# A change to a kernel

A Trainium2 kernel in raw Bass. Each change is traced through the code before it is run; then its result is given, and at the end why.

## The inputs

From the reference program:

~~~python
D_MODEL = 1024
BATCH = 1
SEQ = 256
DEPTH = 2
GRID_W = 64
CTX_LEN = 256
EPS = 1e-6
N_BRANCH = 4
MIX_W = D_MODEL // 4
ML_HEADS = 4
ML_W = MIX_W
ML_DH = ML_W // ML_HEADS
ML_CHUNK = 64
ML_CONV = 3
ML_STATE_COLS = 3 * ML_W + 4 * ML_HEADS
ML_COLS = ML_STATE_COLS + ML_W
GM_GROUPS = 4
GM_CHUNK = 128
GM_W = MIX_W
GM_DG = GM_W // GM_GROUPS
CV_W = MIX_W
CV_K = 31
FT_GROUPS = 4
FT_W = MIX_W
FT_DG = FT_W // FT_GROUPS
GM_OFF = ML_COLS
CV_OFF = GM_OFF + 2 * GM_W
FT_OFF = CV_OFF + 2 * CV_W
GATE_OFF = FT_OFF + FT_W
IN_COLS = GATE_OFF + N_BRANCH * D_MODEL
PEER_HEADS = 8
PEER_TOPK = 16
N_KEYS = 128
N_EXPERTS = N_KEYS * N_KEYS
PEER_DQ = 256
PEER_DK_HALF = PEER_DQ // 2
PEER_BLOCK = 128
N_MIXERS = 2
HEAD_DIM = 128
GDN_HEADS = D_MODEL // HEAD_DIM
GDN_CONV = 4
GDN_CHUNK = 64
NSA_Q_HEADS = D_MODEL // HEAD_DIM
NSA_KV_HEADS = NSA_Q_HEADS // 4
CMP_LEN = 32
CMP_STRIDE = 16
SLC_BLOCK = 64
SLC_TOPK = 16
WINDOW = 512
NSA_Q_BLOCK = 64
MEM_TOKENS = 256
MEM_HEADS = 4
def setup_inputs(seed=0):
    out = dict(first_inputs(seed))
    for name, value in second_inputs(seed + 1).items():
        if name != "x":
            out[name + "_2"] = value
    return out
def setup_inputs(seed=0):
    import zlib
    import numpy as np
    out = dict(_drawn_inputs(seed))
    spreads = {}
    factors = {'norm1_g': 4.612,
     'norm2_g': 4.021,
     'ml_conv_b': 46.9,
     'ml_norm_g': 8.0,
     'gm_ln_g': 8.0,
     'gm_ln_b': 8.0,
     'gm_b_s': 8.0,
     'cv_dw_b': 6.868,
     'cv_ln_g': 8.0,
     'cv_ln_b': 8.0,
     'rel_bias_2': 3.03,
     'norm_mix_w_2': 3.091,
     'norm_ffn_w_2': 2.884,
     'final_norm_w_2': 8.287,
     'mem_norm_w_2': 8.0,
     'gdn_norm_w_2': 5.701,
     'nsa_cmp_pos_k_2': 21.455,
     'nsa_cmp_pos_v_2': 23.211,
     'ffn_conv_b_2': 4.271}
    for name, (base, spread) in spreads.items():
        noise = np.random.default_rng([zlib.crc32(name.encode()), seed]).standard_normal(out[name].shape)
        drawn = base * np.exp(spread * noise) if base else spread * noise
        out[name] = jnp.asarray(drawn.astype(out[name].dtype))
    for name, factor in factors.items():
        out[name] = (out[name] * factor).astype(out[name].dtype)
    return out
~~~

## The kernel

This version passes the check below. Parts that the changes do not touch are left out, as marked.

~~~python
import numpy as np
from contextlib import ExitStack, contextmanager
import concourse.bass as bass
from concourse import mybir
F32 = mybir.dt.float32
U32 = mybir.dt.uint32
F32R = mybir.dt.float32r
ALU = mybir.AluOpType
ACT = mybir.ActivationFunctionType
AX = mybir.AxisListType
ds = bass.ds
P = 128
D = 1024
KD = D // P
# ... lines 15 to 20 left out
MIX = D // 4
# ... lines 22 to 43 left out
def stage(K, *names):
# ... lines 45 to 51 left out
        def _(pool):
            pool.sem_clear(range(retired[0].num, retired[-1].num + 1))
# ... lines 54 to 57 left out
class Chain:
    def __init__(self, engine, sem):
        self.engine, self.sem, self.count = engine, sem, 0
    def __call__(self, instruction):
        self.count += 1
        instruction.then_inc(self.sem, 1)
        self.engine.wait_ge(self.sem, self.count)
def load(K, *pairs, fill=()):
    with stage(K, "loaded") as (block, loaded):
        @block.sync
        def _(sp):
            for dst, src in pairs:
                sp.dma_start(dst, src).then_inc(loaded, 16)
            sp.wait_ge(loaded, 16 * len(pairs))
        @block.vector
        def _(dve):
            for dst, value in fill:
                dve.memset(dst, value)
def is_pair(acts):
    return type(acts) is tuple
# ... lines 78 to 91 left out
def project(K, weights, k_tiles, acts, jobs, width=256, ring=3, engine="scalar", lo_on="gpsimd", extra=(), buffers=None, ahead=0):
# ... lines 93 to 106 left out
    names = ["psum_ready", "psum_free", "step", "hi_ready", "lo_ready", "follow_step", "followed", "extra_in"] + [f"weights{r}" for r in range(ring)]
    K.uid += 1
    with ExitStack() as mem:
        held = buffers or Ring(K, mem, k_tiles, width, ring, split)
        wt, halves = held.wt, held.halves
        first = 1 if ahead and split else 0
        block, ready, free, step, hi_ready, lo_ready, follow_step, followed, extra_in, *loaded = mem.enter_context(stage(K, *names))
        def loads_of(n):
            return n // ring + (0 if n % ring < ahead else 1)
        @block.sync
        def _(sp):
            for n, (c0, cw, _b, _w, _e, _o) in enumerate(parts):
                if n < ahead:
# ... lines 120 to 133 left out
        def _(pe):
            for i, (n, o, w, t) in enumerate(items):
# ... lines 136 to 139 left out
                else:
                    if n >= ahead:
# ... lines 142 to 146 left out
                for k in range(k_tiles):
                    if t is None:
# ... lines 149 to 155 left out
        def split_hi(act, n):
            cw = parts[n][1]
            if n >= ahead:
# ... lines 159 to 162 left out
        def split_lo(dve, n):
            cw = parts[n][1]
            dve.wait_ge(hi_ready, n + 1 - first)
            dve.tensor_tensor(halves[1][:, n % 2, :, 0:cw], wt[:, n % ring, :, 0:cw],
                              halves[0][:, n % 2, :, 0:cw].bitcast(F32), ALU.subtract).then_inc(lo_ready, 1)
# ... lines 168 to 170 left out
        def follow_parts(dve):
            chain = Chain(dve, follow_step)
            if lo_on == "vector" and not first:
                split_lo(dve, 0)
            for n in range(len(parts)):
                if lo_on == "vector" and n + 1 < len(parts):
                    split_lo(dve, n + 1)
# ... lines 178 to 182 left out
        def split_lo_parts(pool):
            for n in range(first, len(parts)):
                split_lo(pool, n)
# ... lines 186 to 190 left out
        def program(split_part, evacuates):
            def run(eng):
                chain = Chain(eng, step) if evacuates else None
                if split and not first:
                    split_part(eng, 0)
                for n in range(len(parts)):
# ... lines 197 to 200 left out
                    for i in of_part[n]:
                        _n, o, w, t = items[i]
                        eng.wait_ge(ready, i + 1)
                        if i and engine == "vector":
                            eng.wait_ge(free, i)
                        if t is None:
# ... lines 207 to 216 left out
        block.scalar(program(split_hi, engine == "scalar"))
# ... lines 218 to 221 left out
        else:
            block.vector(program(split_lo, engine == "vector"))
def transpose(K, groups):
    nc = K.nc
    with stage(K, "turned", "free_even", "free_odd") as (block, turned, free_even, free_odd):
# ... lines 227 to 232 left out
        def _(pe):
            for i, (ins, out) in enumerate(groups):
                if i >= NB:
                    pe.wait_ge(frees[i % 2], i // 2 - 1)
                for j, a in enumerate(ins):
                    p = a.shape[0]
                    last = pe.transpose(bank(i)[:, j, :], a, K.ident[0:p, 0:p])
                last.then_inc(turned, 1)
        @block.scalar
        def _(act):
            for i in range(0, len(groups), 2):
                act.wait_ge(turned, i + 1)
                act.activation(groups[i][1], bank(i), ACT.Copy).then_inc(free_even, 1)
        @block.vector
        def _(dve):
            for i in range(1, len(groups), 2):
                dve.wait_ge(turned, i + 1)
                dve.tensor_copy(groups[i][1], bank(i)).then_inc(free_odd, 1)
def transpose_to_pair(K, groups, ahead=None):
    with stage(K, "turned", "hi_done", "lo_done", "first_in", "rest_in", "ahead_hi") as (block, turned, hi_done, lo_done, first_in, rest_in, ahead_hi):
# ... lines 253 to 256 left out
        def _(sp):
            if ahead:
                ahead.fetch(sp, first_in, rest_in)
                ahead.land(sp, first_in, rest_in)
        @block.tensor
        def _(pe):
            for i, (ins, out) in enumerate(groups):
                if i >= NB:
                    pe.wait_ge(lo_done, i - NB + 1)
                for j, a in enumerate(ins):
                    last = pe.transpose(bank(i)[:, j, :], a, K.ident[:, :])
                last.then_inc(turned, 1)
        @block.scalar
        def _(act):
            for i in range(len(groups)):
                act.wait_ge(turned, i + 1)
                act.activation(groups[i][1][0], bank(i), ACT.Copy).then_inc(hi_done, 1)
            if ahead:
                ahead.split_hi(act, first_in, ahead_hi)
        @block.vector
        def _(dve):
            for i in range(len(groups)):
                hi, lo = groups[i][1]
                dve.wait_ge(hi_done, i + 1)
                dve.tensor_tensor(lo, bank(i), hi.bitcast(F32), ALU.subtract).then_inc(lo_done, 1)
            if ahead:
                ahead.split_lo(dve, ahead_hi)
def rows_to_channels(K, rows, out, tiles, channels, ahead=None):
# ... lines 285 to 288 left out
            groups.append(([rows[:, t, (c + j) * P:(c + j + 1) * P] for j in range(n)],
                           both(out, slice(0, P), slice(c, c + n), slice(t * P, (t + 1) * P))))
    if is_pair(out):
        transpose_to_pair(K, groups, ahead)
    else:
        transpose(K, groups)
def inverse_root(K, values, add):
    with stage(K, "shifted", "rooted") as (block, shifted, rooted):
        @block.vector
        def _(dve):
            dve.tensor_scalar_add(values, values, add).then_inc(shifted, 1)
            dve.wait_ge(rooted, 1)
            dve.reciprocal(values, values)
        @block.scalar
        def _(act):
            act.wait_ge(shifted, 1)
            act.activation(values, values, ACT.Sqrt).then_inc(rooted, 1)
class Ahead:
    def __init__(self, tiles, hi=None, lo=None, raw=None):
        self.tiles, self.hi, self.lo, self.raw = tiles, hi, lo, raw
    def fetch(self, sp, first, rest):
        for i, tile in enumerate(self.tiles):
            for dst, src in tile:
                sp.dma_start(dst, src).then_inc(rest if i else first, 16)
    def land(self, sp, first, rest):
        sp.wait_ge(first, 16 * len(self.tiles[0]))
        if len(self.tiles) > 1:
            sp.wait_ge(rest, 16 * sum(len(tile) for tile in self.tiles[1:]))
# ... lines 317 to 325 stand in the diff
        self.ring = ring
        self.wt = mem.enter_context(K.nc.sbuf_tensor(f"wring{K.uid}", [P, ring, k_tiles, width], F32))
        self.halves = [mem.enter_context(K.nc.sbuf_tensor(f"w{h}{K.uid}", [P, 2, k_tiles, width], F32R)) for h in ("hi", "lo")] if split else None
    def ahead(self, weights, columns):
        tiles = [[(self.wt[:, n, :, 0:cw], weights[:, c0:c0 + cw].rearrange("(k p) n -> p k n", p=P))] for n, (c0, cw) in enumerate(columns)]
        if self.halves is None:
            return Ahead(tiles)
        cw = columns[0][1]
        return Ahead(tiles, self.halves[0][:, 0, :, 0:cw], self.halves[1][:, 0, :, 0:cw], self.wt[:, 0, :, 0:cw])
def norm(K, rows, tiles, gain_of, shift_of, out, chans=None, loads=(), prepare=None, ahead=None):
# ... lines 336 to 343 stand in the diff
        def _(sp):
            for dst, src in loads:
                sp.dma_start(dst, src).then_inc(loads_in, 16)
            if ahead:
                ahead.fetch(sp, first_in, rest_in)
            if loads:
                sp.wait_ge(loads_in, 16 * len(loads))
            if ahead:
                ahead.land(sp, first_in, rest_in)
        @block.scalar
        def _(act):
            for i, t in enumerate(tiles):
                if i:
                    act.wait_ge(squared, i)
                act.activation(K.junk[:, 0:D], rows[:, t, :], ACT.Square, scale=D ** -0.5, accum_out=ss[:, i:i + 1]).then_inc(squared, 1)
            act.wait_ge(eps_added, 1)
            act.activation(ss, ss, ACT.Sqrt).then_inc(rooted, 1)
            for g, (i, c) in enumerate(groups):
                if ahead and ahead.hi is not None and g == 2:
                    ahead.split_hi(act, first_in, ahead_hi)
                t = tiles[i]
                act.wait_ge(turned, g + 1)
                act.activation(chans[0][:, c:c + 4, t * P:(t + 1) * P], bank(g), ACT.Copy).then_inc(hi_done, 1)
        @block.vector
        def _(dve):
            chain = Chain(dve, step)
            if prepare:
                if loads:
                    dve.wait_ge(loads_in, 16 * len(loads))
                prepare(dve)
            dve.wait_ge(squared, n)
            dve.tensor_scalar_add(ss, ss, EPS).then_inc(eps_added, 1)
            dve.wait_ge(rooted, 1)
            chain(dve.reciprocal(ss, ss))
            if loads:
                dve.wait_ge(loads_in, 16 * len(loads))
            for i, t in enumerate(tiles):
                ins = dve.scalar_tensor_tensor(out=out[:, t, :], in0=rows[:, t, :], scalar=ss[:, i:i + 1], in1=gain_of(t), op0=ALU.mult, op1=ALU.mult)
                if shift_of:
                    chain(ins)
                    ins = dve.tensor_tensor(out[:, t, :], out[:, t, :], shift_of(t), ALU.add)
                ins.then_inc(scaled, 1)
            for g, (i, c) in enumerate(groups):
                t = tiles[i]
# ... lines 388 to 395 stand in the diff
                t = tiles[i]
                pe.wait_ge(scaled, i + 1)
                for j in range(4):
                    last = pe.transpose(bank(g)[:, j, :], out[:, t, (c + j) * P:(c + j + 1) * P], K.ident[:, :])
                last.then_inc(turned, 1)
def modulation(K, l, s_cols, mod, gain):
    gain_loads = [(gain[:, :], K.dram["norm1_g"][l:l + 1, :].broadcast_to([P, D]))]
    if l == 0:
        fresh_modulation(K, l, s_cols, mod, gain_loads)
        return []
    return [(mod[c][:, s, :], K.ada[l, s:s + 1, c * D:(c + 1) * D].broadcast_to([P, D])) for c in (1, 0) for s in range(2)] + gain_loads
def fresh_modulation(K, l, s_cols, mod, gain_loads):
    nc = K.nc
    w = K.dram["w_ada"][l]
    n_chunks = 6 * D // 512
    with nc.sbuf_tensor(f"ada_w{l}", [P, 2, KD, 512], F32) as wt, nc.sbuf_tensor(f"ada_b{l}", [2, 6 * D], F32) as ball, \
            nc.sbuf_tensor(f"ada_row{l}", [2, 2, 512], F32) as row:
        with stage(K, "w0", "w1", "bias_in", "gains_in", "row_ready", "row_sum", "row_stored", "mod_in") as \
                (block, w0, w1, bias_in, gains_in, row_ready, row_sum, row_stored, mod_in):
            loaded = (w0, w1)
            @block.sync
            def _(sp):
                for n in range(n_chunks):
                    if n >= 2:
                        sp.wait_ge(row_ready, n - 1)
                    sp.dma_start(wt[:, n % 2, :, :], w[:, n * 512:(n + 1) * 512].rearrange("(k p) n -> p k n", p=P))\
                      .then_inc(loaded[n % 2], 16)
                    if n == 0:
# ... lines 424 to 428 left out
            def _(pe):
                for n in range(n_chunks):
                    pe.wait_ge(loaded[n % 2], 16 * (n // 2 + 1))
                    if n >= 2:
                        pe.wait_ge(row_sum, n - 1)
                    for k in range(KD):
                        last = pe.matmul(K.ps[n % 2][0:2, :], s_cols[:, k, :], wt[:, n % 2, k, :], start=k == 0, stop=k == KD - 1)
                    last.then_inc(row_ready, 1)
            @block.vector
            def _(dve):
                dve.wait_ge(bias_in, 16)
                for n in range(n_chunks):
                    dve.wait_ge(row_ready, n + 1)
                    if n >= 2:
                        dve.wait_ge(row_stored, 16 * (n - 1))
                    dve.tensor_tensor(row[0:2, n % 2, :], K.ps[n % 2][0:2, :], ball[0:2, n * 512:(n + 1) * 512],
                                      ALU.add).then_inc(row_sum, 1)
# ... lines 446 to 460 left out
def mixers(K, l, hT, zTs, yT, shared, qk, vones, gates, osig, y, gm, ft, tiles, streams):
    nc = K.nc
    last_only = len(streams) == 1
    lo, n_t = tiles[0], len(tiles)
    t0 = lo * P
# ... lines 466 to 498 left out
    with ExitStack() as mem:
        def sb(name, shape, dt=F32, scope=mem):
            return scope.enter_context(nc.sbuf_tensor(f"mx_{name}{l}", shape, dt))
        raw = ExitStack()
        wt = sb("w", [P, ring, KD, 256], scope=raw)
        raw.close()
# ... lines 505 to 521 left out
        names = ["w_in0", "w_in1", "w_in2", "wb_in0", "wb_in1", "ml_in", "cv_in", "gm_in", "ft_in", "mask_in", "mod_in",
# ... lines 523 to 527 left out
                 "ft_timed", "ft_copied", "ft_done", "ft_out", "step"]
        with stage(K, *names) as \
                (block, w_in0, w_in1, w_in2, wb_in0, wb_in1, ml_in, cv_in, gm_in, ft_in, mask_in, mod_in,
# ... lines 531 to 535 left out
                 ft_timed, ft_copied, ft_done, ft_out, step):
# ... lines 537 to 585 left out
            def _(pool):
                for n in range(n_w):
                    pool.wait_ge(hi_ready, n + 1)
                    pool.tensor_tensor(w_lo[:, n % ring, :, :], wt[:, n % ring, :, :], w_hi[:, n % slots, :, :].bitcast(F32),
                                       ALU.subtract).then_inc(lo_ready, 1)
            @block.tensor
            def _(pe):
# ... lines 593 to 733 left out
                for i in range(halves_n):
# ... lines 735 to 757 left out
                    elif iteration(i) is not None:
# ... lines 759 to 765 left out
            def _(act):
# ... lines 767 to 772 left out
                def copy_conv():
                    act.wait_ge(cv_turned, 1)
                    for i in range(n_t // 2):
                        act.activation(cv_rows[:, lo + 2 * i:lo + 2 * i + 2, :], K.ps[4 + i][:, :].rearrange("p (t c) -> p t c", c=MIX), ACT.Copy).then_inc(cv_copied, 1)
# ... lines 777 to 817 left out
                for i in range(halves_n):
# ... lines 819 to 835 left out
                    elif iteration(i - 1) is not None:
                        weights_exp(iteration(i - 1))
                    elif i == sums_at + 2:
                        act.wait_ge(ml_stat, 1)
                        act.activation(ss[:, lo:4, :], ss[:, lo:4, :], ACT.Sqrt).then_inc(ml_root, 1)
# ... lines 841 to 848 left out
            def _(dve):
                chain = Chain(dve, step)
# ... lines 851 to 858 left out
                def normalise(which, src, gain_bias, normed):
                    chain(dve.reciprocal(mv[:, which, 0:n_t, 1], mv[:, which, 0:n_t, 1]))
                    for i, t in enumerate(tiles):
                        last = dve.tensor_scalar(src[:, t, :], src[:, t, :], mv[:, which, i, 0:1], mv[:, which, i, 1:2], ALU.subtract, ALU.mult)
# ... lines 863 to 868 left out
                def gate_rows():
# ... lines 870 to 880 left out
                    chain(dve.tensor_tensor(li_r[:, :, :], li_r[:, :, :], cum[:, :, :], ALU.subtract))
# ... lines 882 to 942 left out
                def collect(it):
                    h, d = divmod(it, 2)
                    dve.wait_ge(summed, it + 1)
                    o = K.ps[5][:, 0:260].rearrange("p (t c) -> p t c", c=65)[:, lo:4, :]
                    chain(dve.tensor_tensor(den[:, 0, lo:4], o[:, :, 64], gcol[:, d, lo:4, 1, h], ALU.max))
                    chain(dve.scalar_tensor_tensor(out=den[:, 1, lo:4], in0=o[:, :, 64], scalar=-1.0, in1=den[:, 0, lo:4], op0=ALU.mult, op1=ALU.max))
                    chain(dve.reciprocal(den[:, 1, lo:4], den[:, 1, lo:4]))
                    rd = den[:, 1, lo:4][:, :, None].broadcast_to([P, n_t, DH])
                    dst = hacc[:, lo:4, h * DH:(h + 1) * DH]
# ... lines 952 to 954 left out
                    else:
                        dve.tensor_tensor(tmp[:, lo:4, :], o[:, :, 0:64], rd, ALU.mult).then_inc(out_read, 1)
                        dve.wait_ge(out_read, it + 1)
                        chain(dve.tensor_tensor(dst, dst, tmp[:, lo:4, :], ALU.add))
                def memory_statistics():
                    chain(dve.tensor_tensor(sq[:, lo:4, :], hacc[:, lo:4, :], hacc[:, lo:4, :], ALU.mult))
                    chain(dve.tensor_reduce(ss[:, lo:4, :], sq[:, lo:4, :].rearrange("p t (h d) -> p t h d", h=4), AX.X, ALU.add))
                    dve.tensor_scalar(ss[:, lo:4, :], ss[:, lo:4, :], 1.0 / DH, EPS, ALU.mult, ALU.add).then_inc(ml_stat, 1)
                def memory_norm():
                    dve.wait_ge(ml_root, 1)
                    chain(dve.reciprocal(ss[:, lo:4, :], ss[:, lo:4, :]))
# ... lines 966 to 969 left out
                    chain(dve.tensor_tensor(hacc[:, lo:4, :], hacc[:, lo:4, :], ng[:, None, :].broadcast_to([P, n_t, MIX]), ALU.mult))
                    dve.tensor_tensor(hacc[:, lo:4, :], hacc[:, lo:4, :], osig[:, lo:4, :], ALU.mult).then_inc(ml_normed, 1)
# ... lines 972 to 977 left out
                dve.tensor_tensor(lf[:, :, :], lf[:, :, :], soft[:, :, :], ALU.subtract).then_inc(lf_done, 1)
# ... lines 979 to 991 left out
                for i in range(8, halves_n):
                    it = iteration(i)
                    if it is not None:
# ... lines 995 to 1011 left out
def add_scaled(K, x, scale_of):
    def evacuate(eng, chain, psum, c, t):
        w = psum.shape[1]
        if scale_of is None:
# ... lines 1016 to 1033 left out
class PeerRing:
    def __init__(self, K, mem, l, ring):
        self.ring, self.slots = ring, 3
        with K.nc.sbuf_tensor(f"pr_w{l}", [P, ring, KD, 256], F32) as raw:
            self.raw = raw
        self.lo = mem.enter_context(K.nc.sbuf_tensor(f"pr_wlo{l}", [P, ring, KD, 256], F32R))
        self.hi = mem.enter_context(K.nc.sbuf_tensor(f"pr_whi{l}", [P, self.slots, KD, 256], F32R))
    def ahead(self, tiles):
        return Ahead([[(self.raw[:, n, :, :], tiles[n])] for n in range(self.ring)], self.hi[:, 0, :, :], self.lo[:, 0, :, :], self.raw[:, 0, :, :])
def peer(K, l, hT, x, t0, held):
# ... lines 1044 to 1053 left out
    wt, w_lo, w_hi = held.raw, held.lo, held.hi
# ... lines 1055 to 1073 left out
    with ExitStack() as mem:
        def sb(name, shape, dt=F32, scope=mem):
            return scope.enter_context(nc.sbuf_tensor(f"pr_{name}{l}", shape, dt))
# ... lines 1077 to 1116 left out
        names = ["w_in0", "w_in1", "w_in2", "w_in3", "keys_in", "hi_ready", "lo_ready", "scored", "freed", "key_scored", "sc_copied", "topped",
                 "step", "shifted", "exped", "picked", "turned", "chosen", "hots_made", "paired", "copied",
                 "g_stored0", "g_stored1", "s_stored0", "s_stored1", "s_stored2", "ada_in0", "ada_in1", "row_ready", "row_copied",
                 "row_stored0", "row_stored1", "mod_in", "sg_in0", "sg_in1", "sg_in2", "v_lo", "mulled", "a_hi", "a_lo", "used", "outed", "scaled"]
        with stage(K, *names) as \
                (block, w_in0, w_in1, w_in2, w_in3, keys_in, hi_ready, lo_ready, scored, freed, key_scored, sc_copied, topped,
                 step, shifted, exped, picked, turned, chosen, hots_made, paired, copied,
                 g_stored0, g_stored1, s_stored0, s_stored1, s_stored2, ada_in0, ada_in1, row_ready, row_copied,
                 row_stored0, row_stored1, mod_in, sg_in0, sg_in1, sg_in2, v_lo, mulled, a_hi, a_lo, used, outed, scaled):
# ... lines 1126 to 1128 left out
            def _(sp):
# ... lines 1130 to 1165 left out
                for n in range(ring, first_v + lag - PH):
# ... lines 1167 to 1181 left out
                    if c is not None:
                        fetch_ada(c)
                    c = ada_after(m)
                    if c is not None:
# ... lines 1186 to 1200 left out
            def _(pool):
                def split_lo(n):
                    s = n % slots
                    pool.wait_ge(hi_ready, n)
                    pool.tensor_tensor(w_lo[:, n % ring, :, :], wt[:, n % ring, :, :], w_hi[:, s, :, :].bitcast(F32),
                                       ALU.subtract).then_inc(lo_ready, 1)
                for n in range(first_v):
                    if n + 1 < first_v:
                        split_lo(n + 1)
            @block.tensor
            def _(pe):
# ... lines 1212 to 1231 left out
                def turn(p):
# ... lines 1233 to 1240 left out
                    last.then_inc(turned, 1)
# ... lines 1242 to 1259 left out
                for n in range(first_v):
# ... lines 1261 to 1270 left out
                    if ada_after(m) is not None:
# ... lines 1272 to 1298 left out
            def _(act):
# ... lines 1300 to 1331 left out
                def take_choice(p):
                    act.wait_ge(turned, p + 1)
# ... lines 1334 to 1355 left out
                for n in range(first_v):
# ... lines 1357 to 1372 left out
                    if ada_after(m) is not None:
# ... lines 1374 to 1378 left out
            def _(dve):
                chain = Chain(dve, step)
# ... lines 1381 to 1386 left out
                def choose(p):
# ... lines 1388 to 1401 left out
                    chain(dve.tensor_scalar(row_no[:, 0, :], place[:, 0, :], float(B8), float(B8), ALU.max, ALU.subtract))
# ... lines 1403 to 1407 left out
                    chain(dve.tensor_tensor(half[:, 1, :], place[:, 0, :], place[:, 1, :], ALU.subtract))
# ... lines 1409 to 1420 left out
                    dve.tensor_tensor(g, bests, bests[:, :, 0:1].broadcast_to([P, 2 * PH, TOPK]), ALU.subtract).then_inc(shifted, 1)
# ... lines 1422 to 1444 left out
                def split_v(m):
                    n = first_v + m
                    dve.wait_ge(hi_ready, n)
                    dve.tensor_tensor(w_lo[:, n % ring, :, :], wt[:, n % ring, :, :], w_hi[:, n % slots, :, :].bitcast(F32),
                                      ALU.subtract).then_inc(v_lo, 1)
                for m in range(U):
# ... lines 1451 to 1453 left out
                    dve.tensor_tensor(a2[1][:, m % aslots, :, :], a[:, m % aslots, :, :], a2[0][:, m % aslots, :, :].bitcast(F32),
                                      ALU.subtract).then_inc(a_lo, 1)
                dve.wait_ge(mod_in, 32)
                for o in range(outs):
# ... lines 1458 to 1460 left out
                    dve.tensor_tensor(tmp[:, o % 2, :], K.ps[(6 + o) % 8][:, :], mod5[:, tok // 2, c * 512:(c + 1) * 512], ALU.mult).then_inc(scaled, 1)
                    dve.wait_ge(scaled, o + 1)
                    dst = x[:, tok, c * 512:(c + 1) * 512]
                    dve.tensor_tensor(dst, dst, tmp[:, o % 2, :], ALU.add)
def branch_inputs(K, l, hT, tiles, streams, qk, vones, gates, osig, y, gm, ft, ring):
# ... lines 1466 to 1469 left out
    with ExitStack() as mem:
        def sb(name, shape):
            return mem.enter_context(nc.sbuf_tensor(f"bi_{name}{l}", shape, F32))
# ... lines 1473 to 1515 left out
        project(K, K.dram["w_in"][l], KD, hT, [
# ... lines 1517 to 1521 left out
            (O_OFF, MIX, False, tiles, copy_to(lambda o, t: osig[:, t, :], ACT.Sigmoid))], width=MIX + 16, ring=2, buffers=ring, ahead=2)
def first_layer(K, l, x, s_cols):
# ... lines 1524 to 1529 left out
    with ExitStack() as mem:
        def sb(name, shape, scope=mem):
            return scope.enter_context(nc.sbuf_tensor(f"{name}_l{l}", shape, F32))
        hT = tuple(mem.enter_context(nc.sbuf_tensor(f"hT{h}_l{l}", [P, KD, TALL], F32R)) for h in ("hi", "lo"))
# ... lines 1534 to 1537 left out
        with nc.sbuf_tensor(f"mod01_l{l}", [P, 2, 2, D], F32) as mod01, nc.sbuf_tensor(f"h_l{l}", [P, 4, D], F32) as h, \
                nc.sbuf_tensor(f"gain1_l{l}", [P, D], F32) as gain1:
# ... lines 1540 to 1544 left out
            norm(K, x, all_tiles, lambda t: mod[1][:, t // 2, :], lambda t: mod[0][:, t // 2, :], h, hT, loads=loads, prepare=add_one_times_gain,
                 ahead=ring.ahead(K.dram["w_in"][l], [(0, MIX), (MIX, MIX)]))
# ... lines 1547 to 1550 left out
        with ExitStack() as rows:
# ... lines 1552 to 1566 left out
            project(K, K.dram["w_out"][l], KD, yT, [(0, D, False, tiles, add_scaled(K, x, lambda t: mod2[:, t // 2, :]))],
                    width=512, ring=2, engine="vector", extra=extra)
# ... lines 1569 to 1572 left out
        with ExitStack() as second:
            sb("norm_hole", [P, (120 - 24 - 8 * held.ring) * 256], second)
            h = sb("h2", [P, 4, D], second)
            norm(K, x, tiles, lambda t: mod34[:, 1, t // 2, :], lambda t: mod34[:, 0, t // 2, :], h, hT, prepare=scale_of_second, ahead=held.ahead(K.dram["peer_w_q"][l]))
# ... lines 1577 to 1580 left out
        def _(pe):
            for i, (lhsT, rhs) in enumerate(jobs):
                last = pe.matmul(K.ps[i // 4][:, (i % 4) * P:(i % 4 + 1) * P], lhsT, rhs, start=True, stop=True)
                if i % 4 == 3:
                    last.then_inc(done, 1)
        @block.vector
        def _(dve):
            chain = Chain(dve, step)
            for half in range(len(jobs) // 4):
                dve.wait_ge(done, half + 1)
                evacuate(dve, chain, half, K.ps[half][:, :].rearrange("p (h c) -> p h c", h=4))
def gated_delta(K, j, qkv, ba, z, cat):
    nc = K.nc
    with ExitStack() as mem:
        def sb(name, shape, scope=mem):
            return scope.enter_context(nc.sbuf_tensor(f"gd_{name}", shape, F32))
# ... lines 1597 to 1608 left out
            def _(dve):
                chain = Chain(dve, step)
                dve.tensor_tensor(g[:, :, :], ba[:, :, GH:2 * GH], par[:, 1, :][:, None, :].broadcast_to([P, 2, GH]), ALU.add).then_inc(biased, 1)
                dve.wait_ge(act_step, 5)
                chain(dve.tensor_single_scalar(g[:, :, :], g[:, :, :], 0.0, ALU.max))
                chain(dve.tensor_tensor(g[:, :, :], g[:, :, :], soft[:, :, :], ALU.add))
                chain(dve.tensor_tensor(g[:, :, :], g[:, :, :], par[:, 2, :][:, None, :].broadcast_to([P, 2, GH]), ALU.mult))
                dve.tensor_single_scalar(g[:, :, :], g[:, :, :], -1.0, ALU.mult)
            @block.scalar
            def _(act):
                chain = Chain(act, act_step)
                chain(act.activation(beta[:, :, :], ba[:, :, 0:GH], ACT.Sigmoid))
                chain(act.activation(par[:, 2, :], par[:, 0, :], ACT.Exp))
                act.wait_ge(biased, 1)
                chain(act.activation(soft[:, :, :], g[:, :, :], ACT.Abs))
                chain(act.activation(soft[:, :, :], soft[:, :, :], ACT.Exp, scale=-1.0))
                chain(act.activation(soft[:, :, :], soft[:, :, :], ACT.Ln, bias=1.0))
        n_u = 2 * GH
        with nc.sbuf_tensor("gd_sq", [P, n_u, T1], F32) as sq, nc.sbuf_tensor("gd_unit", [P, n_u, n_u], F32) as unit, \
                nc.sbuf_tensor("gd_inv_norm", [n_u, T1], F32) as inv_norm:
            load(K, (unit[:, :, :], K.dram["c_unit16"]))
            with stage(K, "squared", "summed") as (block, squared, summed):
                @block.scalar
                def _(act):
                    for i in range(0, n_u, 4):
                        act.activation(sq[:, i:i + 4, :], qkv[:, i:i + 4, :], ACT.Square).then_inc(squared, 1)
                @block.tensor
                def _(pe):
                    for i in range(n_u):
                        pe.wait_ge(squared, i // 4 + 1)
                        last = pe.matmul(K.ps[0][0:n_u, 0:T1], unit[:, i, :], sq[:, i, :], start=i == 0, stop=i == n_u - 1)
                    last.then_inc(summed, 1)
                @block.vector
                def _(dve):
                    dve.wait_ge(summed, 1)
                    dve.tensor_copy(inv_norm[:, :], K.ps[0][0:n_u, 0:T1])
# ... lines 1645 to 1647 left out
                def _(pe):
                    for i in range(n_u):
                        ins = pe.matmul(K.ps[i // 2][:, (i % 2) * T1:(i % 2 + 1) * T1], K.ident[0:n_u, i:i + 1].broadcast_to([n_u, P]),
                                        inv_norm[:, :], start=True, stop=True)
                        if i % 2:
                            ins.then_inc(spread, 1)
                @block.vector
                def _(dve):
                    for i in range(n_u // 2):
                        dve.wait_ge(spread, i + 1)
                        dve.tensor_tensor(qkv[:, 2 * i:2 * i + 2, :], qkv[:, 2 * i:2 * i + 2, :],
                                          K.ps[i][:, :].rearrange("p (u t) -> p u t", u=2), ALU.mult)
# ... lines 1660 to 1662 left out
        with stage(K, "summed", "copied") as (block, summed, copied):
            @block.tensor
            def _(pe):
                for t in range(2):
                    pe.matmul(K.ps[0][:, t * GH:(t + 1) * GH], K.tri[:, :], g[:, t, :], start=True, stop=True)
                    last = pe.matmul(K.ps[0][:, (2 + t) * GH:(3 + t) * GH], K.ones[:, :], g[:, t, :], start=True, stop=True)
                last.then_inc(summed, 1)
            @block.vector
            def _(dve):
                dve.wait_ge(summed, 1)
                dve.tensor_copy(gcs[:, :, :, :], K.ps[0][:, 0:4 * GH].rearrange("p (a t h) -> p a t h", a=2, t=2)).then_inc(copied, 1)
                dve.wait_ge(copied, 1)
                dve.tensor_tensor(kd[:, :, :], gcs[:, 1, :, :], gcs[:, 0, :, :], ALU.subtract).then_inc(copied, 1)
            @block.scalar
            def _(act):
                act.wait_ge(copied, 2)
                act.activation(eg[:, :, :], gcs[:, 0, :, :], ACT.Exp)
                act.activation(kd[:, :, :], kd[:, :, :], ACT.Exp)
# ... lines 1681 to 1722 left out
            def _(act):
                for n in range(4):
                    act.wait_ge(ranged, n + 1)
                    act.activation(low[:, n, :, :], low[:, n, :, :], ACT.Exp, scale=-1.0)
                    act.activation(att[:, n, :, :], att[:, n, :, :], ACT.Exp).then_inc(exped, 1)
        inv_t = sb("inv_t", [P, 4, 4, P])
        with ExitStack() as solve:
# ... lines 1730 to 1735 left out
                def _(dve):
                    for n in range(4):
                        dve.tensor_copy(inv[:, n, :, :], K.ident[:, None, :].broadcast_to([P, 4, P]))
                @block.scalar
                def _(act):
                    for n in range(4):
                        act.activation(inv_t[:, n, :, :], K.ident[:, None, :].broadcast_to([P, 4, P]), ACT.Copy)
            with stage(K, "parted", "mid_psum", "mid_copied", "joined", "subbed") as (block, parted, mid_psum, mid_copied, joined, subbed):
                @block.gpsimd
                def _(pool):
                    for m in range(28):
                        lv, n = divmod(m, 4)
                        if m >= 4:
                            pool.wait_ge(mid_psum, m - 3)
                        pool.tensor_tensor(part[:, n, :, :], low[:, n, :, :], level[:, lv, :][:, None, :].broadcast_to([P, 4, P]),
                                           ALU.mult).then_inc(parted, 1)
# ... lines 1752 to 1773 left out
                def _(act):
                    for m in range(28):
                        n = m % 4
                        act.wait_ge(mid_psum, m + 1)
                        if m >= 4:
                            act.wait_ge(joined, m - 3)
                        act.activation(mid[:, n, :, :], K.ps[n][:, :].rearrange("p (h c) -> p h c", h=4), ACT.Copy).then_inc(mid_copied, 1)
                @block.vector
                def _(dve):
                    for m in range(28):
# ... lines 1784 to 1789 left out
                        dve.tensor_tensor(inv[:, n, :, :], inv[:, n, :, :], K.ps[b + 1][:, :].rearrange("p (h c) -> p h c", h=4),
                                          ALU.subtract).then_inc(subbed, 1)
# ... lines 1792 to 1798 left out
            def _(dve):
                for half in range(2):
                    hs = slice(4 * half, 4 * half + 4)
                    dve.tensor_tensor(vb[:, 0, hs, :], vtok[:, 0, hs, :], over(beta[:, 0, :], half), ALU.mult)
                    dve.tensor_tensor(ktok[:, 0, hs, :], ktok[:, 0, hs, :], over(kd[:, 0, :], half), ALU.mult)
# ... lines 1804 to 1829 left out
            def _(dve):
                chain = Chain(dve, step)
                for t in range(2):
                    chain(dve.tensor_tensor(vb[:, t, :, :], o[:, t, :, :], o[:, t, :, :], ALU.mult))
                    chain(dve.tensor_reduce(ss[:, t, :], vb[:, t, :, :], AX.X, ALU.add))
                dve.tensor_single_scalar(ss[:, :, :], ss[:, :, :], 1.0 / P, ALU.mult)
# ... lines 1836 to 1838 left out
            def _(dve):
                chain = Chain(dve, step)
                for t in range(2):
                    ov = o[:, t, :, :]
                    chain(dve.tensor_tensor(ov, ov, ss[:, t, :][:, :, None].broadcast_to([P, GH, P]), ALU.mult))
                    chain(dve.tensor_tensor(ov, ov, gain[:, None, :].broadcast_to([P, GH, P]), ALU.mult))
                    dve.tensor_tensor(cat[:, t, 0:D].rearrange("p (h c) -> p h c", h=GH), ov,
                                      z[:, t, :].rearrange("p (h c) -> p h c", h=GH), ALU.mult)
def attend(K, items, scale):
# ... lines 1848 to 1850 left out
    with ExitStack() as mem:
        def sb(name, shape):
            return mem.enter_context(nc.sbuf_tensor(f"at_{name}{K.uid}", shape, F32))
# ... lines 1854 to 1856 left out
        with stage(K, "scored", "scaled", "maxed", "exped", "turned", "pt_ready", "outed", "finished", "step") as \
                (block, scored, scaled, maxed, exped, turned, pt_ready, outed, finished, step):
            @block.tensor
            def _(pe):
                def score(n):
                    q, k = items[n][0:2]
                    if n >= 2:
                        pe.wait_ge(scaled, n - 1)
                    pe.matmul(K.ps[n % 2][:, 0:k.shape[1]], q, k, start=True, stop=True).then_inc(scored, 1)
                score(0)
                for n in range(N):
# ... lines 1868 to 1875 left out
                    last.then_inc(turned, 1)
# ... lines 1877 to 1883 left out
            def _(act):
                for n in range(N):
                    width = items[n][1].shape[1]
                    act.wait_ge(maxed, n + 1)
                    if n >= 2:
                        act.wait_ge(turned, n - 1)
                    act.activation(pr[:, n % 2, 0:width], sc[:, n % 2, 0:width], ACT.Exp, bias=neg_max[:, n:n + 1],
                                   accum_out=total[:, n:n + 1]).then_inc(exped, 1)
                    act.wait_ge(turned, n + 1)
# ... lines 1893 to 1896 left out
            def _(dve):
                chain = Chain(dve, step)
                def head(n):
# ... lines 1900 to 1905 left out
                    if bias is None:
                        dve.tensor_single_scalar(s, K.ps[n % 2][:, 0:width], scale, ALU.mult).then_inc(scaled, 1)
                    else:
                        dve.scalar_tensor_tensor(out=s, in0=K.ps[n % 2][:, 0:width], scalar=scale, in1=bias,
                                                 op0=ALU.mult, op1=ALU.add).then_inc(scaled, 1)
                    dve.wait_ge(scaled, n + 1)
# ... lines 1912 to 1926 left out
def memory_attention(K, l, mem_rows, qmT, cat, ring):
    nc = K.nc
    with ExitStack() as mem:
        def sb(name, shape):
            return mem.enter_context(nc.sbuf_tensor(f"ma_{name}{l}", shape, F32))
        mT = tuple(mem.enter_context(nc.sbuf_tensor(f"ma_mT{h}{l}", [P, KD, T1], F32R)) for h in ("hi", "lo"))
        with nc.sbuf_tensor(f"ma_gain{l}", [P, D], F32) as gain, nc.sbuf_tensor(f"ma_h{l}", [P, 2, D], F32) as h:
            norm(K, mem_rows, [0, 1], lambda t: gain[:, :], None, h, mT, loads=[(gain[:, :], K.dram["mem_norm_w"][l:l + 1, :].broadcast_to([P, D]))],
                 ahead=ring.ahead(K.dram["mem_w_kv"][l], [(c, 256) for c in range(0, 768, 256)]))
# ... lines 1936 to 1941 left out
def gdn_layer(K, l, j, hT, cat, qmT, ring):
    nc = K.nc
    with ExitStack() as mem:
        def sb(name, shape, scope=mem):
            return scope.enter_context(nc.sbuf_tensor(f"gl_{name}", shape, F32))
# ... lines 1947 to 1973 left out
def sparse_attention(K, j, hT, cat, qmT, ring):
    nc = K.nc
    with ExitStack() as mem:
        def sb(name, shape, scope=mem):
            return scope.enter_context(nc.sbuf_tensor(f"ns_{name}", shape, F32))
# ... lines 1979 to 2004 left out
                def _(pe):
                    for h in range(GH):
                        pe.matmul(K.ps[h][:, 0:W], rel[:, h:h + 1].broadcast_to([32, P]), hot[:, :], start=True, stop=True).then_inc(spread, 1)
                @block.scalar
                def _(act):
                    for h in range(GH):
                        act.wait_ge(spread, h + 1)
                        act.activation(wide[:, h, :], K.ps[h][:, 0:W], ACT.Copy).then_inc(copied, 1)
                @block.sync
                def _(sp):
                    sp.wait_ge(copied, GH)
                    sp.dma_start(K.skew.rearrange("h p w -> p h w"), wide[:, :, :]).then_inc(stored, 16)
                    sp.wait_ge(stored, 16)
                    sp.dma_start(bias[:, :, :], bass.AP(K.skew.tensor, P - 1, [[W - 1, P], [P * W, GH], [1, T1]])).then_inc(skewed, 16)
                    sp.wait_ge(skewed, 16)
                @block.vector
                def _(dve):
                    dve.wait_ge(skewed, 16)
                    dve.tensor_tensor(bias[:, :, P:T1], bias[:, :, P:T1], causal[:, None, :].broadcast_to([P, GH, P]), ALU.add)
        kcT, vc = sb("kcT", [P, 2, N_CMP]), sb("vc", [N_CMP, 2, P])
        for which, (pos_in, w1_in, w2_in) in enumerate(((K.dram["pos_k"], K.dram["w1_k"], K.dram["w2_k"]), (K.dram["pos_v"], K.dram["w1_v"], K.dram["w2_v"]))):
# ... lines 2026 to 2060 left out
                    def _(act):
                        act.wait_ge(hidden, 1)
                        act.activation(hid[:, :, :], K.ps[0][:, 0:2 * N_CMP].rearrange("p (g n) -> p g n", g=2), ACT.Silu).then_inc(acted, 1)
        with ExitStack() as tmp:
# ... lines 2065 to 2071 left out
            with stage(K, "scored", "shifted", "exped", "step", "weighted", "turned", "copied", "outed") as \
                    (block, scored, shifted, exped, step, weighted, turned, copied, outed):
                @block.tensor
                def _(pe):
# ... lines 2076 to 2084 left out
                    for b in range(4):
# ... lines 2086 to 2088 left out
                        last.then_inc(turned, 1)
# ... lines 2090 to 2096 left out
                def _(act):
                    act.wait_ge(shifted, 1)
                    act.activation(s[:, :, :, 0:N_CMP], s[:, :, :, 0:N_CMP], ACT.Exp).then_inc(exped, 1)
                    for b in range(4):
                        act.wait_ge(turned, b + 1)
# ... lines 2102 to 2144 left out
def conv_glu(K, l, hT, x, normed):
    nc = K.nc
    J = D_FF // P
    with ExitStack() as mem:
        def sb(name, shape, scope=mem):
            return scope.enter_context(nc.sbuf_tensor(f"gu_{name}{l}", shape, F32))
        actT = tuple(mem.enter_context(nc.sbuf_tensor(f"gu_act{h}{l}", [P, J, T1], F32R)) for h in ("hi", "lo"))
        cw, cb = sb("cw", [P, J, 3]), sb("cb", [P, J])
        dn_w = sb("dn_w", [P, 4, D])
        with ExitStack() as up:
            w = sb("w", [P, 3, KD, T1], up)
            halves = tuple(up.enter_context(nc.sbuf_tensor(f"gu_w{h}{l}", [P, 2, KD, T1], F32R)) for h in ("hi", "lo"))
# ... lines 2157 to 2164 left out
            with stage(K, "w0", "w1", "w2", "gate_psum", "value_psum", "padded", "step", "conved", "acted", "closed",
# ... lines 2166 to 2219 left out
                def _(dve):
                    chain = Chain(dve, step)
                    def split_lo(n):
                        dve.wait_ge(hi_ready, n)
                        dve.tensor_tensor(halves[1][:, n % 2, :, :], w[:, n % 3, :, :], halves[0][:, n % 2, :, :].bitcast(F32),
                                          ALU.subtract).then_inc(lo_ready, 1)
# ... lines 2226 to 2258 left out
        halves = tuple(mem.enter_context(nc.sbuf_tensor(f"dn_{h}{l}", [P, 3, D], F32R)) for h in ("hi", "lo"))
# ... lines 2260 to 2262 left out
            def _(sp):
                for k in range(4, J):
                    sp.wait_ge(lo_ready, k - 3)
                    sp.dma_start(w[:, k % 4, :], K.dram["ffn_w_down"][l][k * P:(k + 1) * P, :]).then_inc(loaded[k % 4], 16)
            @block.scalar
            def _(act):
                for k in range(J):
                    if k >= 4:
                        act.wait_ge(loaded[k % 4], 16 * (k // 4))
                    if k >= 3:
                        act.wait_ge(used, k - 2)
                    act.activation(halves[0][:, k % 3, :], w[:, k % 4, :], ACT.Copy).then_inc(hi_ready, 1)
# ... lines 2275 to 2294 left out
def second_block(K, x):
    nc = K.nc
    with nc.sbuf_tensor("mem_rows", [P, 2, D], F32) as mem_rows:
        load(K, (mem_rows[:, :, :], K.dram["mem"].rearrange("(t p) d -> p t d", p=P)))
        for l in range(DEPTH):
            def normed(tag, weights, hT, ahead, loads=()):
                with nc.sbuf_tensor(f"b2_gain{tag}", [P, D], F32) as gain, nc.sbuf_tensor(f"b2_h{tag}", [P, 2, D], F32) as h:
                    norm(K, x, [0, 1], lambda t: gain[:, :], None, h, hT, loads=[(gain[:, :], weights.broadcast_to([P, D])), *loads], ahead=ahead)
            with ExitStack() as mix:
                def sb(name, shape):
                    return mix.enter_context(nc.sbuf_tensor(f"b2_{name}{l}", shape, F32))
                cat, qmT = sb("cat", [P, 2, CAT]), sb("qmT", [P, MEM_H, T1])
                with nc.sbuf_tensor(f"b2_hThi{l}", [P, KD, T1], F32R) as hi, nc.sbuf_tensor(f"b2_hTlo{l}", [P, KD, T1], F32R) as lo:
                    hT = (hi, lo)
                    with ExitStack() as upper:
                        upper.enter_context(nc.sbuf_tensor(f"b2_hole{l}", [P, 60 * 256], F32))
# ... lines 2311 to 2315 left out
                catT = tuple(mix.enter_context(nc.sbuf_tensor(f"b2_catT{h}{l}", [P, CAT // P, T1], F32R)) for h in ("hi", "lo"))
# ... lines 2317 to 2320 left out
            with nc.sbuf_tensor(f"b2_fThi{l}", [P, KD, T1], F32R) as hi, nc.sbuf_tensor(f"b2_fTlo{l}", [P, KD, T1], F32R) as lo:
                conv_glu(K, l, (hi, lo), x, normed)
def build(nc, K):
    K.nc = nc
    K.uid = K.stages = 0
    K.sems = [[nc.alloc_semaphore(name=f"set{s}_{i}") for i in range(SEMS)] for s in range(2)]
    with ExitStack() as mem:
        def sb(name, shape):
            return mem.enter_context(nc.sbuf_tensor(name, shape, F32))
        K.ps = [mem.enter_context(nc.psum_tensor(f"bank{i}", [P, 512], F32)) for i in range(8)]
        K.ident, K.ones, K.tri, K.iota = sb("ident", [P, P]), sb("ones", [P, P]), sb("tri", [P, P]), sb("iota", [P, P])
        K.junk, K.small = sb("junk", [P, D]), sb("small", [P, 256])
# ... lines 2333 to 2335 left out
        with nc.sbuf_tensor("grid_pos", [P, 2, D], F32) as pos:
# ... lines 2337 to 2340 left out
                def _(dve):
                    dve.tensor_tensor(x[:, 2:4, :], x[:, 2:4, :], pos[:, :, :], ALU.add)
                @block.scalar
                def _(act):
                    act.activation(s_cols[:, :, :], s_cols[:, :, :], ACT.Silu)
# ... lines 2346 to 2348 left out
        with nc.sbuf_tensor("mid_gain", [P, D], F32) as gain:
            norm(K, x2, [0, 1], lambda t: gain[:, :], None, x2, loads=[(gain[:, :], K.dram["final_norm_g"].broadcast_to([P, D]))])
        second_block(K, x2)
        with nc.sbuf_tensor("fin_gain", [P, D], F32) as gain, nc.sbuf_tensor("fin_rows", [P, 2, D], F32) as rows:
# ... lines 2353 to 2355 left out
                def _(sp):
                    sp.dma_start(K.out.rearrange("(t p) d -> p t d", p=P), rows[:, :, :]).then_inc(stored, 16)
                    sp.wait_ge(stored, 16)
# ... lines 2359 to 2443 left out
~~~

## The check

Each version is built for the chip and then run in the instruction-level simulator with its race detector on. The run must end, and the outputs must be finite and agree with the reference within bounds. A version can fail by a data race, a semaphore race, a deadlock, NaN or inf, wrong values, a read of memory that it has not written, or a refusal by the build. The simulator fills memory that was never written with NaN and refuses most reads of bytes that still belong to an earlier tile.

## Change 1, to the kernel above

~~~diff
--- before.py
+++ after.py
@@ -317,9 +317,9 @@
     def split_hi(self, act, first, hi_done):
         act.wait_ge(first, 16 * len(self.tiles[0]))
         act.activation(self.hi, self.raw, ACT.Copy).then_inc(hi_done, 1)
-    def split_lo(self, dve, hi_done):
-        dve.wait_ge(hi_done, 1)
-        dve.tensor_tensor(self.lo, self.raw, self.hi.bitcast(F32), ALU.subtract)
+    def split_lo(self, engine, hi_done):
+        engine.wait_ge(hi_done, 1)
+        return engine.tensor_tensor(self.lo, self.raw, self.hi.bitcast(F32), ALU.subtract)
 class Ring:
     def __init__(self, K, mem, k_tiles, width, ring, split=True):
         K.uid += 1
@@ -336,8 +336,8 @@
     n = len(tiles)
     ss = K.small[:, 0:n]
     groups = [(i, c) for i in range(n) for c in range(0, KD, 4)] if chans is not None else []
-    with stage(K, "squared", "eps_added", "rooted", "step", "scaled", "turned", "hi_done", "lo_done", "loads_in", "first_in", "rest_in", "ahead_hi") as \
-            (block, squared, eps_added, rooted, step, scaled, turned, hi_done, lo_done, loads_in, first_in, rest_in, ahead_hi):
+    with stage(K, "squared", "eps_added", "rooted", "step", "scaled", "turned", "hi_done", "lo_done", "loads_in", "first_in", "rest_in", "ahead_hi", "ahead_lo") as \
+            (block, squared, eps_added, rooted, step, scaled, turned, hi_done, lo_done, loads_in, first_in, rest_in, ahead_hi, ahead_lo):
         def bank(g):
             return K.ps[g % 8][:, :].rearrange("f (n p) -> f n p", n=4)
         @block.sync
@@ -388,8 +388,12 @@
                 cols = slice(t * P, (t + 1) * P)
                 dve.wait_ge(hi_done, g + 1)
                 dve.tensor_tensor(chans[1][:, c:c + 4, cols], bank(g), chans[0][:, c:c + 4, cols].bitcast(F32), ALU.subtract).then_inc(lo_done, 1)
-                if ahead and ahead.lo is not None and g == 2:
-                    ahead.split_lo(dve, ahead_hi)
+            if ahead and ahead.lo is not None:
+                dve.wait_ge(ahead_lo, 1)
+        @block.gpsimd
+        def _(pool):
+            if ahead and ahead.lo is not None:
+                ahead.split_lo(pool, ahead_hi).then_inc(ahead_lo, 1)
         @block.tensor
         def _(pe):
             for g, (i, c) in enumerate(groups):
~~~

### Trace

1. The diff, hunk by hunk.
   - `Ahead.split_lo`: the parameter is renamed from `dve` to `engine`, and the instruction is now returned. Buffers `self.lo`, `self.raw` and `self.hi` are the same.
   - `norm` stage: one more name, `"ahead_lo"`, is added to both the string list and the unpacked tuple.
   - `norm` vector program: the `g == 2` split is removed, and `dve.wait_ge(ahead_lo, 1)` is added after the group loop.
   - `norm` gpsimd program: new. It runs the split once and increments `ahead_lo` by 1.

2. Names and unpacking. The strings are squared, eps_added, rooted, step, scaled, turned, hi_done, lo_done, loads_in, first_in, rest_in, ahead_hi, ahead_lo, which makes 13. The tuple after `block` holds the same 13 in the same order. Does the semaphore set have room? `stage` in `peer` takes more than 40 names from the same kind of set (`SEMS` each), so 13 fits.

3. Callers of `split_lo` on an `Ahead`. `transpose_to_pair` calls `ahead.split_lo(dve, ahead_hi)` positionally and ignores the value, so the rename is harmless there. `project`, `conv_glu` and `peer` define their own local `split_lo`. In `norm` the returned instruction carries `.then_inc(ahead_lo, 1)`; without the new `return` this would be a call on None, but the `return` is present.

4. Is the operand set legal on GpSimd? `self.lo` is F32R in SBUF, `self.raw` is F32 in SBUF, and `self.hi.bitcast(F32)` is in SBUF. The Trainium skill's PSUM page bars GpSimd from PSUM; none of the three is a PSUM tensor, since `K.ps` is used only through `bank(g)`. The form equals `pool.tensor_tensor(w_lo[...], wt[...], w_hi[...].bitcast(F32), ALU.subtract)` in `peer`, with the same dtypes and [128, 8, cw] shapes. All three start at partition 0, so each core works on its own partitions.

5. Is a second gpsimd program in one block accepted? `stage` itself registers one that runs `pool.sem_clear(range(retired[0].num, retired[-1].num + 1))`. `mixers`, `peer` and the `parted` stage of `gated_delta` register another inside the same kind of stage, so programs on one engine add up. Where `ahead` is None the new program is empty, just as the sync program of `transpose_to_pair` is when it gets no `ahead`.

6. Could that `sem_clear` wipe `ahead_hi` or `ahead_lo` of the running stage? `K.sems` has two sets, and the clear names `retired`. The lines that choose the sets are left out. The new semaphore comes from the same `stage` call as the twelve others, and `peer` has pool waits on `hi_ready` in a stage of the same kind, so a clear hitting the current set would already break those. The new name adds no different lifetime.

7. Data into the split. ScalarE at g=2 runs `act.wait_ge(first, 16 * len(self.tiles[0]))`, then the Copy raw→hi with `ahead_hi` +1. Pool waits for `ahead_hi >= 1` and then reads raw slot 0 and hi. The raw read follows the DMA transitively: DMA, `first_in`, the Copy, `ahead_hi`, pool. The hi read follows the Copy's completion. A DMA's 16 counts could be mixed with those of another DMA on one semaphore, but the other tiles use `rest_in`, so `16 * len(self.tiles[0])` on `first_in` means tile 0 has landed.

8. In-place case. In `PeerRing`, `raw` leaves its `with` before `lo` is allocated, with equal size [P, ring, KD, 256] at 4 bytes, so `lo` appears to lie on `raw`. Does pool overwriting raw slot 0 race with anything? ScalarE's Copy is the other reader and is ordered by `ahead_hi`. The remaining DMAs go to slots 1 and up. The operation is element for element over identical ranges, which `peer` also does on pool. Closed by the `ahead_hi` wait.

9. The split may now run earlier: formerly it stood behind all `scaled` operations and `hi_done` 3 on VectorE. Trip by trip for 2 tiles: groups are (0,0), (0,4), (1,0), (1,4). ScalarE reaches g=2 after `turned` 2, which needs only `scaled` 1. So pool may write `lo` while VectorE scales tile 1, reading `rows`, `ss`, `gain_of(t)` and perhaps writing `out`. Does `lo` share bytes with those? In `memory_attention`, `gain` and `h` are open while `ring` is used; in `first_layer`, `norm_hole` precedes `h2` above `held`. ScalarE already writes `hi`, of the same held allocation, in this window. Sync writes `raw` from the beginning, which also covers `lo` in the aliased case. For `Ring`, the three tensors are entered in one `mem`. The call scopes of some rings are left out, but the printed allocations show no live tensor placed on `lo`.

10. Does pool's read or write meet VectorE's group work? VectorE reads `bank(g)` and `chans[0]` and writes `chans[1]`, all different tensors. Sharing the SBUF port pair is a lock that delays one side, according to the Trainium skill's SBUF page, so it changes time only. Pool issues no DMA here; all loads are on sync.

11. Deadlock? Pool needs `ahead_hi`, given by ScalarE at `g == 2`. That requires more than two groups. Printed norms with `ahead` pass `chans`: `hT` in `first_layer`, `mT` in `memory_attention` and `hT` in `normed`. With 2 tiles there are 4 groups, with 4 tiles 8. The calls with no `chans`, such as `mid_gain`, pass no `ahead`. A call with `ahead` but no groups would now hang where the old code did not, but none is printed.

12. Does the final VectorE wait block a producer? ScalarE's g=2 depends on `first_in` and on `turned` for earlier groups; `turned` depends on `scaled`. `scaled` is issued before the group loop, and every `lo_done` inside it. The wait on `ahead_lo` comes after both, so no cycle exists. If `hi` and `lo` are None, as `Ring` with `split=False` gives, `Ahead(tiles)` makes the guard false on both pool and VectorE; `hi` and `lo` are always set together.

13. Consumer of `lo` slot 0. In `project`, `first = 1` means nothing waits on a split of part 0; TensorE takes `halves[1][:, 0]` as ready. The split completes with `ahead_lo` 1, which VectorE awaits before its program ends. GpSimd completion for a write means the data landed in SBUF, as the GPSIMD page of the Trainium skill says, so the stage's end has the write behind it.

14. Semaphore counts. `ahead_lo` gets one increment and one waiter; `ahead_hi` has one increment and pool as its waiter instead of VectorE. Both are drained before VectorE leaves the stage, so a later clear is ordered through it.

15. VectorE neighbours after the removal: subtract for g=2 and subtract for g=3 are adjacent, write distinct `chans[1]` ranges and wait on `hi_done` 3 and 4. No operand passes between them, so no read-after-write arises.

16. Weighing. No fault was found. The riskiest new access is pool's write to `ahead.lo`, which in `PeerRing` falls on `raw`. It is closed by `engine.wait_ge(hi_done, 1)` on its inputs and by `dve.wait_ge(ahead_lo, 1)` for what follows. The remaining doubt is placement in left-out scopes. The forecast is that the version passes.

Verdict before the run: it passes the check (chance of passing: 94 in 100).

### Result

The version passed the check. It also gave the right result on a Trainium2 chip.

## Why change 1 passed

A near version failed with a data race:

~~~text
RaceCondition: Single-core race (core 0)
WRITE(wring1) without proper synchronization with prior op READ(wring1) which is Pool instruction #6, but this WRITE is only synchronized with Pool instructions through #4. The current op is SDMA packets on HWDGE queue of SP (qSPDynamicHW) engines 0,1,2,3,4,5,6,7,8,9,10,11,12,13,14,15 (#28 on engine 0).
Prior Instruction I-465 :  PL TensorTensor wait:S[set0_11]>=1 out=[dt.float32r@wlo1_set:[[4352, 128], [272, 8], [1, 256]]] in=[dt.float32@wring1_set:[[4352, 128], [272, 8], [1, 256]], dt.float32@whi1_set:[[4352, 128], [272, 8], [1, 256]]] op=AluOpType.subtract 
[cut]
~~~

From that version to this one:

~~~diff
--- before.py
+++ after.py
@@ -320,5 +320,5 @@
     def split_lo(self, engine, hi_done):
         engine.wait_ge(hi_done, 1)
-        engine.tensor_tensor(self.lo, self.raw, self.hi.bitcast(F32), ALU.subtract)
+        return engine.tensor_tensor(self.lo, self.raw, self.hi.bitcast(F32), ALU.subtract)
 class Ring:
     def __init__(self, K, mem, k_tiles, width, ring, split=True):
@@ -337,6 +337,6 @@
     ss = K.small[:, 0:n]
     groups = [(i, c) for i in range(n) for c in range(0, KD, 4)] if chans is not None else []
-    with stage(K, "squared", "eps_added", "rooted", "step", "scaled", "turned", "hi_done", "lo_done", "loads_in", "first_in", "rest_in", "ahead_hi") as \
-            (block, squared, eps_added, rooted, step, scaled, turned, hi_done, lo_done, loads_in, first_in, rest_in, ahead_hi):
+    with stage(K, "squared", "eps_added", "rooted", "step", "scaled", "turned", "hi_done", "lo_done", "loads_in", "first_in", "rest_in", "ahead_hi", "ahead_lo") as \
+            (block, squared, eps_added, rooted, step, scaled, turned, hi_done, lo_done, loads_in, first_in, rest_in, ahead_hi, ahead_lo):
         def bank(g):
             return K.ps[g % 8][:, :].rearrange("f (n p) -> f n p", n=4)
@@ -389,8 +389,10 @@
                 dve.wait_ge(hi_done, g + 1)
                 dve.tensor_tensor(chans[1][:, c:c + 4, cols], bank(g), chans[0][:, c:c + 4, cols].bitcast(F32), ALU.subtract).then_inc(lo_done, 1)
+            if ahead and ahead.lo is not None:
+                dve.wait_ge(ahead_lo, 1)
         @block.gpsimd
         def _(pool):
             if ahead and ahead.lo is not None:
-                ahead.split_lo(pool, ahead_hi)
+                ahead.split_lo(pool, ahead_hi).then_inc(ahead_lo, 1)
         @block.tensor
         def _(pe):
~~~

The easiest place to break was the end of the norm stage. Pool reads raw slot 0 of the weight ring and writes lo slot 0, and a later stage uses both. In the near version `ahead.split_lo(pool, ahead_hi)` had no increment and no waiter. Its message names a Pool TensorTensor reading `wring1_set` and writing `wlo1_set`, followed by an SP-queue DMA write to `wring1` ordered only through Pool #4, while the read is #6.

The 4352-element row with a 272-element step over 8 k tiles is two slots of width `MIX + 16`, which points to the `ring=2`, `ahead=2` ring in `branch_inputs`. The write is likely the refill of slot 0 for part 2; its printed loop does not show the wait. `project` cannot count this split: with `first = 1`, `for n in range(first, len(parts))` starts at part 1.

The fix is the returned instruction, `.then_inc(ahead_lo, 1)`, and `dve.wait_ge(ahead_lo, 1)` at the end of VectorE's program. The rule, from the message and the GPSIMD page, is that a Pool instruction's completion orders what waits on its semaphore; with no such wait and no explicit drain of Pool behind the read, the later DMA was ordered only through #4. That wait ends Pool's read and write before VectorE leaves the stage. How the stage's end passes the order on to SP is not printed; the passing run shows that it does.

The trace in hindsight. Steps 13 and 14 decided it: VectorE awaits `ahead_lo` before its program ends. The trace was incomplete. It followed the write to lo, and step 16 called the `PeerRing` write the riskiest access, while the near run fails on Pool's read of raw slot 0 in `wring1` against a later DMA. Step 13 rested on left-out lines for what TensorE waits on in `project`, step 6 on those that choose the semaphore sets, step 9 on those that place some rings. The simulator result settles these doubts for the simulator; the chip run gave right values, which does not prove that no race exists.

To carry over. When a split of preloaded weights moves to Pool, check that its own completion is counted and awaited before the stage ends, and follow both its output and its source slot to the later DMA that refills that slot.
